# A change to a kernel

A Trainium2 kernel in raw Bass. Each change is traced through the code before it is run; then its result is given, and at the end why.

## The inputs

From the reference program:

~~~python
D_MODEL = 1024
BATCH = 1
SEQ = 256
DEPTH = 1
HEAD_DIM = 64
NSA_HEADS = 8
NSA_KV_HEADS = 2
NSA_GROUP = NSA_HEADS // NSA_KV_HEADS
SB_HEADS = 8
CMP_BLOCK = 32
CMP_STRIDE = 16
CMP_HIDDEN = HEAD_DIM
SEL_BLOCK = 64
SEL_TOPK = 16
WINDOW = 512
NSA_QBLOCK = 64
SB_QBLOCK = 128
N_BUCKETS = 32
MAX_DISTANCE = 128
D_FF = 4 * D_MODEL
EPS = 1e-6
FORCED_BONUS = 1e4
NEG_BLOCK = -1e9
NEG_LOGIT = -1e30
Q_A_W = NSA_HEADS * HEAD_DIM
KV_A_W = NSA_KV_HEADS * HEAD_DIM
GATE_A_W = NSA_HEADS * 3
SB_W = SB_HEADS * HEAD_DIM
IN_SPLITS = (Q_A_W, KV_A_W, KV_A_W, KV_A_W, KV_A_W, KV_A_W, KV_A_W, GATE_A_W, SB_W, SB_W, SB_W, D_MODEL, D_MODEL)
IN_WIDTH = Q_A_W + 6 * KV_A_W + GATE_A_W + 3 * SB_W + 2 * D_MODEL
MEM_LEN = 256
CHUNK = 128
SG_GROUPS = 8
SG_GROUP_DIM = 64
SG_WIDTH = SG_GROUPS * SG_GROUP_DIM
MLA_HEADS = 8
MLA_NOPE = 64
MLA_ROPE = 32
MLA_V = 64
MLA_QK = MLA_NOPE + MLA_ROPE
MLA_Q_RANK = 384
MLA_KV_RANK = 256
MLA_WIDTH = MLA_HEADS * MLA_V
MEM_HEADS = 4
COL_U = 0
def setup_inputs(seed=0):
    out = dict(first_inputs(seed))
    for name, value in second_inputs(seed + 1).items():
        if name != "x":
            out[name + "_2"] = value
    return out
def setup_inputs(seed=0):
    import zlib
    import numpy as np
    out = dict(_drawn_inputs(seed))
    spreads = {}
    factors = {'rel_bias': 3.27,
     'norm1_g': 8.0,
     'norm2_g': 5.325,
     'cmp_k_w1': 3.374,
     'cmp_k_w2': 3.211,
     'q_norm_g': 8.0,
     'k_norm_g': 8.0,
     'ffn1_norm_2': 2.901,
     'mix_norm_2': 2.846,
     'b_gate_2': 21.573,
     'sg_ln_g_2': 39.058,
     'sg_ln_b_2': 64.0,
     'mla_cq_norm_2': 8.0,
     'mla_ckv_norm_2': 8.0,
     'mla_q_norm_2': 8.0,
     'mla_k_norm_2': 8.0,
     'mem_norm_2': 8.0,
     'mem_q_norm_2': 8.0,
     'mem_k_norm_2': 8.0,
     'ffn2_norm_2': 10.623,
     'sg_b_2': 6.536}
    for name, (base, spread) in spreads.items():
        noise = np.random.default_rng([zlib.crc32(name.encode()), seed]).standard_normal(out[name].shape)
        drawn = base * np.exp(spread * noise) if base else spread * noise
        out[name] = __import__('jax').numpy.asarray(drawn.astype(out[name].dtype))
    for name, factor in factors.items():
        out[name] = (out[name] * factor).astype(out[name].dtype)
    return out
~~~

## The kernel

This version passes the check below. Parts that the changes do not touch are left out, as marked.

~~~python
from contextlib import ExitStack
import numpy as np
import concourse.bass as bass
from concourse import mybir
F32 = mybir.dt.float32
F32R = mybir.dt.float32r
I32 = mybir.dt.int32
ACT = mybir.ActivationFunctionType
ALU = mybir.AluOpType
AX = mybir.AxisListType
P = 128
T = 256
TT = T // P
D = 1024
KD = D // P
# ... lines 16 to 31 left out
SQ = 3
# ... lines 33 to 164 left out
MATRICES = ["ones", "ident", "halves", "neg_suffix", "neg_ones", "before", "not_before", "spread",
# ... lines 166 to 168 left out
def shape_constants():
# ... lines 170 to 173 left out
    m[MAT["ones"]] = 1
# ... lines 175 to 233 left out
def later_proj_names():
# ... lines 235 to 243 left out
    out += [f"cq{b}" for b in range(3)] + [f"ckv{b}" for b in range(2)] + ["kr"] + [f"qm{b}" for b in range(4)]
# ... lines 245 to 261 left out
def later_attn_names():
# ... lines 263 to 266 left out
    out += ["ss_cq", "ss_ckv"] + [f"ss_qm{b}" for b in range(3)] + ["sv0", "sv1", "ss_qm3"]
# ... lines 268 to 284 left out
def build(nc, stream, ada, c_d, x_t, mem_t, cols_d, mats_d, buckets_d, table_d, pos_d, cmp_w2_d,
# ... lines 286 to 288 left out
    with ExitStack() as ctx:
        def sb(name, shape, dt=F32):
            return ctx.enter_context(nc.sbuf_tensor(name, shape, dt))
        def sem(name):
            return ctx.enter_context(nc.semaphore(name))
# ... lines 294 to 300 left out
        def R(ap):
            return bass.AP(rounded_view[ap.tensor.name], ap.offset, ap.ap)
# ... lines 303 to 313 left out
        mod = sb("mod", [P, 48])
        mats = sb_split("mats", [P, len(MATRICES), P])
        ident_rounded = sb("ident_rounded", [P, P], F32R)
        cols = sb("cols", [P, N_COLS])
        half_bias = sb("half_bias", [P, 24])
        x = sb("x", [P, KD, T])
        u_both = sb_split("u", [P, 2 * KD, T])
        u, u_lo = u_both[:, 0::2, :], u_both[:, 1::2, :]
        body = sb_split("body", [P, 64, T])
        shared, wide = body[:, 0:32, :], body[:, 32:64, :]
        hidden, hidden_lo = body[:, 0::2, :], body[:, 1::2, :]
        raw, raw_lo = hidden[:, KF2:KF2 + KD, :], hidden_lo[:, KF2:KF2 + KD, :]
        pair_k = shared[:, 0:8, :]
        pair_q = shared[:, 8:16, :]
        bias = shared[:, 16:24, :]
        attn_a, attn_b = shared[:, 24:28, :], shared[:, 28:32, :]
        attn_c = bias[:, 0:4, :]
        k_squares = bias[:, 4:8, :]
        mem_hi, mem_lo = shared[:, 4:12, :], bias
        attn_a_lo1, attn_b_lo1 = pair_k[:, 0:4, :], pair_q[:, 4:8, :]
        attn_a_lo2, attn_c_lo2 = pair_q[:, 0:4, :], bias[:, 4:8, :]
        cmp_sb = attn_a[0:CMP_ROWS, 0, :].rearrange("p (w c) -> p w c", w=2)
        cmp_w2 = attn_a[:, 1, :].rearrange("p (w c) -> p w c", w=2)
        gates, merged = wide[:, 0:24, :], wide[:, 24:32, :]
# ... lines 338 to 343 stand in the diff
        part = sb("part", [P, 2, T])
        mem_k = sb("mem_k", [P, 4, T])
        mem_v = sb("mem_v", [P, TT, 512])
        qa = sb("qa", [P, 4, T])
        kcat = sb_split("kcat", [P, 2, 528])
        attn_b_lo2 = flat(kcat[:, :, :])[:, 0:1024].rearrange("p (b t) -> p b t", t=T)
        vcat = sb("vcat", [P, TT, 2, 2, P])
        cmp_exp = sb("cmp_exp", [P, 2, 16])
        cmp_turned = sb("cmp_turned", [P, 2, 16])
        cmp_k = sb("cmp_k", [P, 4, 16])
        pair_v = sb("pair_v", [P, TT, 8, P])
        bias_cmp = sb("bias_cmp", [P, 8, TT, N_CMP])
        lines = sb("lines", [P, 1024])
        buckets, bias_line, sg_b = lines[0:33, 0:512], lines[0:8, 512:1024], lines[0:1, :]
        vcmp = lines[:, 0:256].rearrange("p (s c) -> p s c", s=2)
        table = sb("table", [33, 8])
        gate_exp = sb("gate_exp", [P, TT, 24])
        gate_t = sb("gate_t", [P, 8, 6])
        sbw = flat(wide[:, 12:24, :]).rearrange("p (a b c) -> p a b c", a=2, b=4)
        logit = flat(wide[:, 24:32, :]).rearrange("p (a b) -> p a b", a=2)
        nsa_weights = [flat(wide[:, 28:32, :]), flat(wide[:, 24:28, :])]
        ada_flat = flat(ada_acc[:, :, :])
        latent_lo = wide[:, 24:29, :]
        latent = ada_flat[:, 0:1280].rearrange("p (b t) -> p b t", t=T)
# ... lines 368 to 383 left out
        spare += [flat(bias[:, 0:4, :]), flat(bias[:, 4:8, :]), flat(attn_b), flat(qa[:, :, :]), flat(mem_v[:, :, :])]
# ... lines 385 to 404 left out
        squares_ready, k_squares_ready = sem("squares_ready"), sem("k_squares_ready")
        raw_rounded, raw_ready = sem("raw_rounded"), sem("raw_ready")
        row_squares_ready, row_rinv_ready = sem("row_squares_ready"), sem("row_rinv_ready")
        row_gathering, row_gathered = sem("row_gathering"), sem("row_gathered")
        rinv_ready, normed = sem("rinv_ready"), sem("normed")
        u_normed, u_rounded, u_ready = sem("u_normed"), sem("u_rounded"), sem("u_ready")
        mod_ready, half_bias_ready = sem("mod_ready"), sem("half_bias_ready")
        gate_t_ready, tanh_ready = sem("gate_t_ready"), sem("tanh_ready")
        cmp_bounded, cmp_exp_ready, gate_exp_ready = sem("cmp_bounded"), sem("cmp_exp_ready"), sem("gate_exp_ready")
        cmp_rinv_ready, cmp_k_ready = sem("cmp_rinv_ready"), sem("cmp_k_ready")
        sb_log_ready, softplus_ready, sb_logits_ready = sem("sb_log_ready"), sem("softplus_ready"), sem("sb_logits_ready")
        logits_ready, weights_raw, weights_ready = sem("logits_ready"), sem("weights_raw"), sem("weights_ready")
        merged_raw, merged_rounded, merged_ready = sem("merged_raw"), sem("merged_rounded"), sem("merged_ready")
        silu_ready = sem("silu_ready")
        gate_scaled, half_copied = sem("gate_scaled"), sem("half_copied")
        def gated_before(before):
            return 0 if before == KF else KF2 - 1
        def halves_before(before):
            return KF - W1_WIDE + (0 if before == KF else 2 * KF2 - 2)
        mask_rounded = sem("mask_rounded")
        lines_cleared = sem("lines_cleared")
        hidden_raw, hidden_rounded, hidden_ready = sem("hidden_raw"), sem("hidden_rounded"), sem("hidden_ready")
        latent_ready, k_pe_ready = sem("latent_ready"), sem("k_pe_ready")
        rope_angle_ready, rope_ready = sem("rope_angle_ready"), sem("rope_ready")
        sg_var_ready, sg_dev_ready, sg_ln_ready = sem("sg_var_ready"), sem("sg_dev_ready"), sem("sg_ln_ready")
        sg_ready = sem("sg_ready")
# ... lines 431 to 436 stand in the diff
            b, k = where[name]
            eng.wait_ge(bank_full[b], k + 1)
        def evacuated(eng, name):
            b, k = where[name]
            eng.wait_ge(bank_free[b], k + 1)
        first_plain = [c[0] for c in stream_chunks()].index("cmp_k_w1") // SLOT
        split_slots = [n for n in range(n_slots) if not first_plain <= n < first_plain + 2 * CMP_CHUNKS // SLOT]
        nth_split = {n: q for q, n in enumerate(split_slots)}
        first_of_pool = nth_split[next(i for i, c in enumerate(stream_chunks()) if c[0] == "w_in" and c[2] == span(C_MB)) // SLOT]
        def by_pool(q):
            return False
        def splits_before(q, pool):
            return sum(by_pool(i) == pool for i in range(q))
        def gathered_blocks(row):
            return KD - 1
        slot_at = {"x_ss": 0, **{f"u{k}": 2 * k for k in range(KD)}}
        def ada_part(j):
            return slice(j * KD, (j + 1) * KD)
        def slot_weights(n):
            return ring[:, n % RING * SLOT * P:(n % RING + 1) * SLOT * P]
        def slot_round(q):
            return rounded[:, q % HALVES * SLOT * P:(q % HALVES + 1) * SLOT * P]
        def splitter(split):
# ... lines 460 to 465 left out
        def bank(name):
            return psum[where[name][0]]
        def free(ins, name):
            ins.then_inc(bank_free[where[name][0]], 1)
        def mat(name):
            return mats[:, MAT[name], :]
# ... lines 472 to 536 left out
        def _(pe):
            at = {"chunk": 0, "owed": 0, "squares": 0}
            def mm(out, lhs, rhs, start=False, stop=False):
                return nc.tensor.matmul(out, lhs, rhs, start=start, stop=stop, skip_group_check=True)
            def claim(name):
                b, k = where[name]
                if k:
                    pe.wait_ge(bank_free[b], k)
                return psum[b]
            def done(ins, name):
                ins.then_inc(bank_full[where[name][0]], 1)
                slot_at[name] = max(at["chunk"] - 1, 0) // SLOT
# ... lines 549 to 570 left out
            def project(name, k, rhs, ready=None):
                ps = claim(name)
# ... lines 573 to 581 left out
                done(ins, name)
            def project_wide(name, k, rhs, ready=None):
                ps = claim(name)
# ... lines 585 to 596 left out
                done(ins, name)
            def project_first(name, rhs, rounded, ready, before, halfway=None):
                ps = claim(name)
# ... lines 600 to 614 left out
                done(ins, name)
            def project_first_two(names, rhs, rounded, ready, before, halfway=None):
                hi, lo = rhs
                ps, weights, chunks = [claim(n) for n in names], [], []
# ... lines 619 to 641 left out
            def project_tokens(names, k, lhs, width, halfway=None, ready=None):
                ps = [claim(n) for n in names]
                hi, lo = lhs
                for i in range(k):
                    if halfway and i == k // 2:
                        halfway()
                    chunk = at["chunk"]
                    w_hi, w_lo = take(width // P)
                    if ready:
                        ready(i)
                    for t in range(TT):
                        at_t = slice(t * P, (t + 1) * P)
                        ins = mm(ps[t][:, 0:width], R(hi[:, i, at_t]), w_hi, i == 0)
                        if t == 0:
                            give_back(ins, chunk)
                        mm(ps[t][:, 0:width], R(hi[:, i, at_t]), w_lo)
                        ins = mm(ps[t][:, 0:width], R(lo[:, i, at_t]), w_hi, stop=i == k - 1)
                        if i == k - 1:
                            done(ins, names[t])
            def sum_squares(name, matrix, n=1):
                ps = claim("ss_" + name)
                for i in range(n):
                    q = at["squares"]
                    at["squares"] += 1
# ... lines 666 to 671 stand in the diff
                pe.wait_ge(latent_squares_summed, 1 if name == "cq" else 2)
                done(mm(ps[:, 0:T], mat("ones"), squares[:, (at["squares"] - n) % SQ, :], True, True), "ss_" + name)
            def sum_gathered(name, row):
                ps = claim(name)
                pe.wait_ge(row_gathered, row - ROW_1 + 1)
                n = gathered_blocks(row)
                mm(ps[:, 0:T], mat("ones"), row_squares[:, n - 1, :], True)
                for i in range(n, KD):
                    pe.wait_ge(row_squares_ready, row * KD + i + 1)
                    ins = mm(ps[:, 0:T], mat("ones"), row_squares[:, i, :], stop=i == KD - 1)
                done(ins, name)
            def sum_x_squares():
                ps = claim("x_ss")
                blocks = [*range(0, 2 * X_PAIRS, 2), *range(2 * X_PAIRS, KD)]
                for n, i in enumerate(blocks):
                    if n < X_PAIRS:
                        pe.wait_ge(x_pairs_summed, n + 1)
                    else:
                        pe.wait_ge(row_squares_ready, i + 1)
                    ins = mm(ps[:, 0:T], mat("ones"), merged[:, i, :], n == 0, n == len(blocks) - 1)
                done(ins, "x_ss")
            u_parts, hidden_parts, mem_parts = (u, u_lo), (hidden, hidden_lo), (mem_hi, mem_lo)
            def keep_warm(n):
                for _ in range(n):
                    mm(psum[WARM_BANK][:, 0:P], mat("ones"), mat("ones"), True, True)
            def spread_c():
                for n, h in enumerate(c_halves):
                    pe.wait_ge(c_silu_ready, n + 1)
                    done(mm(claim(f"c{n}")[:, 0:512], mat("ones"), c_rows[:, h], True, True), f"c{n}")
# ... lines 701 to 706 left out
            done(mm(claim("bias")[0:8, 0:512], table[:, :], buckets[:, :], True, True), "bias")
# ... lines 708 to 712 left out
            def first_tokens(names, k, w_hi, w_lo):
                for t, n in enumerate(names):
# ... lines 715 to 718 left out
                    if k == KD - 1 and len(names) > 1 and n.startswith("vsb"):
                        done(ins, n)
# ... lines 721 to 729 left out
            for n in FIRST_BANKS:
                if opens(n):
                    claim(n)
# ... lines 733 to 756 left out
            project("ga", KD, u_parts)
            project("ks", KD, u_parts)
            ps = claim("mem_ss")
            pe.wait_ge(mem_summed, 3)
            done(mm(ps[:, 0:T], mat("ones"), mem_squares[:, 0, :], True, True), "mem_ss")
            project("kw", KD, u_parts)
            pe.wait_ge(loaded["mats"], 16)
            sum_squares("ks", "halves")
            for b in range(4):
                project(f"qa{b}", KD, u_parts)
                sum_squares(f"qa{b - 1}" if b else "kw", "halves")
            pe.wait_ge(loaded["small"], 48)
            for w, n in enumerate("kv"):
                evacuated(pe, n + "c")
                if n == "v":
                    sum_squares("qa3", "halves")
                name = f"cmp_hid_{n}"
                ps = claim(name)
# ... lines 775 to 782 left out
                done(ins, name)
            def cmp_turn():
                for w, n in enumerate("kv"):
                    evacuated(pe, f"cmp_hid_{n}")
                    ps = claim(f"cmp_turn_{n}")
                    done(mm(ps[:, 0:2 * N_CMP], cmp_sb[:, w, :], mats[0:CMP_ROWS, MAT["spread"], 0:2 * N_CMP],
                            True, True), f"cmp_turn_{n}")
                evacuated(pe, "ga")
                ps = claim("ga_turn")
                for t in range(TT):
                    ins = mm(ps[:, t * 24:(t + 1) * 24], gate_raw[:, t * P:(t + 1) * P], mats[0:24, MAT["ident"], 0:24], t == 0, t == TT - 1)
                done(ins, "ga_turn")
            def cmp_out():
                evacuated(pe, "cmp_turn_k")
                ps = claim("cmp_out_k")
                done(mm(ps[:, 0:N_CMP], cmp_w2[:, 0, :], cmp_turned[:, 0, 0:N_CMP], True, True), "cmp_out_k")
                evacuated(pe, "cmp_turn_v")
                ps = claim("cmp_out_v")
                done(mm(ps[0:N_CMP, 0:P], cmp_turned[:, 1, 0:N_CMP], cmp_w2[:, 1, :], True, True), "cmp_out_v")
            def cmp_sum():
                evacuated(pe, "cmp_out_k")
                done(mm(claim("ss_cmp")[:, 0:N_CMP], mat("halves"), cmp_k[:, 1, 0:N_CMP], True, True), "ss_cmp")
            def sb_scores(b):
                evacuated(pe, f"kb{b}")
                evacuated(pe, f"qb{b}")
                heads = [(2 * b + s, own, claim(f"sbz{2 * b + s}")) for s, own in enumerate((LO, HI))]
                for h, own, ps in heads:
                    mm(ps[:, 0:T], pair_k[own, h, 0:P], pair_q[own, b, :], True)
                for h, own, ps in heads:
                    done(mm(ps[:, T:T + P], pair_k[own, h, P:T], pair_q[own, b, P:T], stop=True), f"sbz{h}")
            def sb_logits(h):
# ... lines 814 to 816 left out
                mm(ps[:, 0:T], mat("neg_suffix"), soft[:, 0:T])
                mm(ps[:, P:T], mat("neg_ones"), soft[:, T:T + P])
                mm(ps[:, T:T + P], mat("neg_suffix"), soft[:, T:T + P])
# ... lines 820 to 822 left out
                masks = R(mat("not_before")).unsqueeze(1).to_broadcast([P, 2, P])
                mm(diagonal, ident_rounded[:, :], masks, stop=True).then_inc(sb_logits_ready, 1)
            def pair_values(b, name, weights):
                ps = claim(name)
# ... lines 827 to 830 left out
                done(ins, name)
# ... lines 832 to 835 left out
            def nsa_scores(b):
# ... lines 837 to 840 left out
                for c in "ba":
                    for i, *_ in heads:
                        claim(f"nsa{i}{c}")
                for i, q0, q1, k in heads:
                    mm(bank(f"nsa{i}b")[:, 0:T], q1, both_tiles(k, 0), True)
                for i, q0, q1, k in heads:
                    done(mm(bank(f"nsa{i}b")[:, T:2 * T], q1, both_tiles(k, P), stop=True), f"nsa{i}b")
                for i, q0, q1, k in heads:
                    mm(bank(f"nsa{i}a")[:, 0:272], q0, k[:, 0:272], True)
                for i, q0, q1, k in heads:
                    done(mm(bank(f"nsa{i}a")[:, 272:288], q1, k[:, T:272], stop=True), f"nsa{i}a")
            def turn_block(ps, at_col, src):
                return nc.tensor.transpose(ps[:, at_col:at_col + P], src, mat("ident"))
            def nsa_turn(i):
                pe.wait_ge(weights_ready, i + 1)
                w = nsa_weights[i % 2]
                for t, c in enumerate("sw"):
                    turn_block(claim(f"nsat{i}{c}")[0:N_CMP], 384, w[:, 768 + 16 * t:768 + 16 * t + N_CMP])
                for br, c in enumerate("sw"):
# ... lines 860 to 863 left out
                    done(turn_block(ps, T, w[:, late + P:late + T]), f"nsat{i}{c}")
            def nsa_values(b):
                name = f"nsao{b}"
                ps = claim(name)
# ... lines 868 to 876 left out
                done(ins, name)
# ... lines 878 to 880 left out
            for h in range(8):
                project(f"ma{h}", KD, u_parts)
# ... lines 883 to 898 left out
            project("mb0", KD, u_parts)
            sb_values(3)
            def up_sb(m):
                project(f"up_sb{m}", 4, (attn_b, attn_b_lo1), (lambda i: evacuated(pe, f"sbo{i}")) if m == 0 else None)
            for i in range(8):
                if i:
                    project(f"mb{i}", KD, u_parts)
# ... lines 906 to 917 left out
            for m in range(KD):
# ... lines 919 to 921 left out
                if m - 1 in MEM_KEYS_AT:
                    sum_squares(f"mem_k{MEM_KEYS_AT[m - 1]}", "ones")
# ... lines 924 to 929 left out
            project_tokens(["mem_v0", "mem_v1"], KD, mem_parts, 512, lambda: sum_squares("mem_k3", "ones"))
            project_first_two(("w1_0", "w1_1"), u_parts, u_rounded, u_ready, ROW_1 * KD)
            for m in range(2, KF):
                (project_wide if m >= W1_WIDE else project)(f"w1_{m}", KD, u_parts)
            for m in range(KD):
                project_wide(f"w2_{m}", KF, hidden_parts, (lambda i: pe.wait_ge(hidden_ready, i + 1)) if m == 0 else None)
            def swiglu(p, row, before):
                project_first_two((f"{p}g0", f"{p}u0"), u_parts, u_rounded, u_ready, row * KD,
                                  lambda: sum_gathered(f"x{row - ROW_1 + 1}_ss", row))
                for m in range(1, KF2):
                    project_wide(f"{p}g{m}", KD, u_parts)
                    project_wide(f"{p}u{m}", KD, u_parts)
                for m in range(KD):
                    (project if row == ROW_4 and m == KD - 1 else project_wide)(
                        f"{p}d{m}", KF2, hidden_parts, (lambda i: pe.wait_ge(hidden_ready, before + i + 1)) if m == 0 else None)
            swiglu("f1", ROW_2, KF)
            raw_parts = (raw, raw_lo)
            project_first("cq0", raw_parts, raw_rounded, raw_ready, 0, lambda: sum_gathered("x3_ss", ROW_3))
            project("cq1", KD, raw_parts)
            project("cq2", KD, raw_parts)
            project_first("ckv0", u_parts, u_rounded, u_ready, ROW_3 * KD)
            project("ckv1", KD, u_parts)
            sum_added("cq", 3)
            project("kr", KD, u_parts)
# ... lines 954 to 968 stand in the diff
                    sum_squares(f"uq{h - 1}", "q_odd" if (h - 1) % 2 else "q_even")
            def sum_k_squares(b):
                for h in (2 * b, 2 * b + 1):
                    pe.wait_ge(k_squares_ready, h + 1)
                    done(mm(claim(f"ss_uk{h}")[:, 0:T], mat("ones"), k_squares[:, 2 * (h % 2) + b % 2, :], True, True),
                         f"ss_uk{h}")
            kv_latent = (latent[:, 3:5, :], latent_lo[:, 3:5, :])
            for b in range(RAW_GATES):
                project(f"uk{b}", 2, kv_latent, (lambda i: pe.wait_ge(latent_ready, 4 + i)) if b == 0 else None)
                if b == 0:
                    sum_squares("uq7", "q_odd")
                project(f"gate{b}", KD, u_parts)
                sum_k_squares(b)
            project_tokens(["uv0", "uv1"], 2, kv_latent, 512)
            for b in range(2):
                project(f"su{b}", KD, u_parts)
            def scores(i):
                if i < 8:
                    ps = claim(f"mla{i}")
                    mm(ps[:, 0:P], pair_q[:, i, 0:P], pair_k[:, i, 0:P], True)
                    done(mm(ps[:, P:384], pair_q[:, i, P:T], pair_k[:, i, :], stop=True), f"mla{i}")
                else:
                    h = i - 8
                    evacuated(pe, f"qm{h}")
                    evacuated(pe, f"mem_k{h}")
                    ps = claim(f"mem{h}")
                    mm(ps[:, 0:T], qa[:, h, 0:P], mem_k[:, h, :], True)
                    done(mm(ps[:, T:2 * T], qa[:, h, P:T], mem_k[:, h, :], stop=True), f"mem{h}")
            def turn(i):
                pe.wait_ge(weights_ready, 8 + i + 1)
                w = logit[:, 1 - i % 2, :]
                if i < 8:
                    ps = claim(f"mlat{i}")
                    for j in range(3):
                        ins = turn_block(ps, j * P, w[:, j * P:(j + 1) * P])
                    done(ins, f"mlat{i}")
                else:
                    ps = claim(f"memt{i - 8}")
# ... lines 1007 to 1010 left out
                    done(ins, f"memt{i - 8}")
# ... lines 1012 to 1015 left out
            def memory_values(h):
                w = turned[:, h % 2, 0, :]
                evacuated(pe, f"memt{h}")
                ps = claim(f"memo{h}")
                mm(ps[:, 0:T], mem_v[:, 0, h * P:(h + 1) * P], w[:, 0:T], True)
                done(mm(ps[:, 0:T], mem_v[:, 1, h * P:(h + 1) * P], w[:, T:2 * T], stop=True), f"memo{h}")
# ... lines 1022 to 1025 left out
            for b in range(2, 4):
                project(f"su{b}", KD, u_parts)
            def spatial(b, c):
                name = f"sg{b}{c}"
                ps = claim(name)
                mm(ps[:, 0:T], sg_v[:, c, b * P:(b + 1) * P], sg_w[:, 2 * b:2 * b + 2, :], True)
                done(mm(ps[:, 0:T], mat("ones"), lines[:, b * T:(b + 1) * T], stop=True), name)
            for i in range(12):
                if i < 10:
                    project(f"gate{2 * i + RAW_GATES}", KD, u_parts)
                    project(f"gate{2 * i + RAW_GATES + 1}", KD, u_parts)
# ... lines 1037 to 1040 left out
                else:
                    for m in range(KD):
# ... lines 1043 to 1048 left out
                        project(f"br_b{m}", 4, (attn_b, attn_b_lo2), (lambda i: evacuated(pe, f"mlao{i}")) if m == 0 else None)
# ... lines 1050 to 1070 left out
            for m in (0, 2, 4, 5):
                claim(f"mix2_{m}")
# ... lines 1073 to 1090 left out
        def _(pool):
# ... lines 1092 to 1098 left out
            def split_slot(q):
                pool.wait_ge(slot_rounded, q + 1)
                w = slot_weights(split_slots[q])
                pool.tensor_tensor(R(w), w, R(slot_round(q)), ALU.subtract).then_inc(slot_split_by_pool, 1)
# ... lines 1103 to 1162 left out
            gather_squares(ROW_1, "mix", lambda i: load_ada(ADA_MIX + i - 1, ADA_MIX + i))
            split_slots_until("mem_v1")
            load_ada(ADA_MIX + gathered_blocks(ROW_1) - 1, 48 - ADA_EARLY)
            pool.wait_ge(ada_summed, 48)
            pool.dma_start(sg_w[:, :, :], sg_w_d).then_inc(loaded["sg"], 16)
            pool.dma_start(sg_ln[:, :, :], sg_ln_d).then_inc(loaded["sg"], 16)
            pool.memset(lines[:, :], 0.0).then_inc(lines_cleared, 1)
            pool.wait_ge(lines_cleared, 1)
            pool.dma_start(sg_b, sg_b_d).then_inc(loaded["sg"], 16)
            pool.wait_ge(loaded["sg"], 48)
            pool.affine_select(out=sg_w[:, :, :], in_=sg_w[:, :, :], compare_op=ALU.is_ge, fill=0.0, base=0,
                               pattern=[[0, 8], [1, P]], channel_multiplier=-1).then_inc(sg_w_ready, 1)
            def add_latent_squares(first, n):
                q = first % SQ
                for i in range(1, n):
                    pool.wait_ge(squares_ready, first + i + 1)
                    if i > 1:
                        pool.wait_ge(latent_squares_adding, i - 1)
                    ins = pool.tensor_tensor(squares[:, q, :], squares[:, q, :], squares[:, (first + i) % SQ, :], ALU.add)
                    if i < n - 1:
                        ins.then_inc(latent_squares_adding, 1)
                ins.then_inc(latent_squares_summed, 1)
            for row, last in ((ROW_2, "w2_"), (ROW_3, "f1d"), (ROW_4, "mix2_")):
                gather_squares(row, last)
# ... lines 1187 to 1192 stand in the diff
            n_squares, n_rinv, n_row = [0], [0], [0]
            step = chain(act, act_step)
            a = nc.scalar.activation
            def round_slot(q, n):
                act.wait_ge(slot_full[n % RING], 16 * (n // RING + 1))
                if q >= HALVES:
                    act.wait_ge(slot_used, split_slots[q - HALVES] + 1)
                a(R(slot_round(q)), slot_weights(n), ACT.Copy).then_inc(slot_rounded, 1)
            ahead = splitter(round_slot)
            def output(name, reach=HALVES):
                ahead(name, reach)
                full(act, name)
            def taken(name):
                ahead(name)
                evacuated(act, name)
            def square(name):
                n = n_squares[0]
# ... lines 1210 to 1215 stand in the diff
                output("ss_" + name)
                free(a(log_ms[:, :], bank("ss_" + name)[:, 0:T], ACT.Ln, scale=1.0 / width, bias=col("eps")), "ss_" + name)
                taken("ss_" + name)
                if last_reader:
                    last_reader()
                a(rinv[:, n % 2, :], log_ms[:, :], ACT.Exp, scale=-0.5).then_inc(rinv_ready, 1)
                act.wait_ge(rinv_ready, n + 1)
            def row_square(dst, src, ready=None):
                for i in range(KD):
                    if ready:
                        ready(i)
                    a(dst[:, i, :], src[:, i, :], ACT.Square).then_inc(row_squares_ready, 1)
            def row_inv(name, reach=HALVES):
                n_row[0] += 1
                output(name, reach)
                free(a(log_ms[:, :], bank(name)[:, 0:T], ACT.Ln, scale=1.0 / D, bias=col("eps")), name)
                evacuated(act, name)
                a(row_rinv[:, :], log_ms[:, :], ACT.Exp, scale=-0.5).then_inc(row_rinv_ready, 1)
                act.wait_ge(row_rinv_ready, n_row[0])
            def round_row(row, hi, lo):
                for i in range(KD):
                    act.wait_ge(u_normed, (row - (row > ROW_2)) * KD + i + 1)
                    a(R(hi[:, i, :]), lo[:, i, :], ACT.Copy).then_inc(u_rounded, 1)
# ... lines 1239 to 1245 left out
            def copy(dst, name, src=None, reach=HALVES, **kw):
                output(name, reach)
                free(a(dst, bank(name)[:, 0:T] if src is None else src, ACT.Copy, **kw), name)
            def spread_heads(dst, name):
# ... lines 1250 to 1252 left out
                a(dst[:, :, 0, 0:HD], src[:, :, 0, :], ACT.Copy)
                free(a(dst[:, :, 1, HD:P], src[:, :, 1, :], ACT.Copy), name)
# ... lines 1255 to 1263 left out
            for k in range(KD):
# ... lines 1265 to 1269 left out
                if k == 0:
                    full(act, "bias")
                    free(a(bias_line, bank("bias")[0:8, :], ACT.Copy, scale=HD ** 0.5), "bias")
            for i in range(KD):
                act.wait_ge(loaded["mem" if i < KD // 2 else "mem_end"], 16)
                a(mem_squares[:, i, :], mem_n[:, i, :], ACT.Square).then_inc(row_squares_ready, 1)
# ... lines 1276 to 1278 left out
            for t in range(TT):
                src = bank(f"vsw{t}")[:, t * T:(t + 1) * T].rearrange("p (r s d) -> p r s d", r=2, d=HD)
                a(vcat[:, t, :, 0, 0:HD], src[:, :, 0, :], ACT.Copy)
                free(a(vcat[:, t, :, 1, HD:P], src[:, :, 1, :], ACT.Copy), f"vsw{t}")
            for t in range(TT):
                spread_heads(pair_v[:, t, :, :], f"vsb{t}")
            for w, n in enumerate(("kc", "vc")):
                output(n)
                for h, own in enumerate((LO, HI)):
                    for e, rr in enumerate((LO, HI)):
                        ins = a(kc_ext[rr, w, h, 0:T - e], bank(n)[own, w * T + e:(w + 1) * T], ACT.Copy)
                free(ins, n)
            def key_blocks(first):
                for b in (first, first + 1):
                    output(f"kb{b}")
                    ps = bank(f"kb{b}")[:, b % 2 * T:(b % 2 + 1) * T]
                    a(pair_k[LO, 2 * b, :], ps[LO, :], ACT.Copy)
                    free(a(pair_k[HI, 2 * b + 1, :], ps[HI, :], ACT.Copy), f"kb{b}")
            copy(gate_raw, "ga", bank("ga")[0:24, 0:T])
            key_blocks(0)
            square("ks")
            row_inv("mem_ss")
            square("kw")
            key_blocks(2)
            inv_rms("ks", HD, None)
            for b in range(4):
                square(f"qa{b}")
# ... lines 1306 to 1309 left out
            a(ident_rounded[:, :], mat("ident"), ACT.Copy).then_inc(mask_rounded, 1)
            a(R(mat("not_before")), mat("not_before"), ACT.Copy).then_inc(mask_rounded, 1)
# ... lines 1312 to 1340 left out
            for h in range(8):
# ... lines 1342 to 1352 left out
                if h == 1:
                    output("cmp_out_k")
                    a(cmp_k[:, 0, 0:N_CMP], bank("cmp_out_k")[:, 0:N_CMP], ACT.Copy)
                    free(a(cmp_k[:, 1, 0:N_CMP], bank("cmp_out_k")[:, 0:N_CMP], ACT.Square), "cmp_out_k")
# ... lines 1357 to 1359 left out
                    a(vcmp[0:N_CMP, 0, 0:HD], ps[0:N_CMP, 0:HD], ACT.Copy)
                    free(a(vcmp[0:N_CMP, 1, HD:P], ps[0:N_CMP, HD:P], ACT.Copy), "cmp_out_v")
# ... lines 1362 to 1371 left out
            for i in range(8):
# ... lines 1373 to 1376 left out
                for br, c in enumerate("sw"):
                    output(f"nsat{i}{c}")
                    ps = bank(f"nsat{i}{c}")
                    a(turned[:, i % 2, br, 0:384], ps[:, 0:384], ACT.Copy)
                    free(a(turned_c[0:N_CMP, i % 2, br, :], ps[0:N_CMP, 384:512], ACT.Copy), f"nsat{i}{c}")
# ... lines 1382 to 1384 left out
            def round_merged(before, lo, first=None, then=None):
                for m in range(KD):
# ... lines 1387 to 1393 left out
                    a(R(merged[:, m, :]), lo[:, m, :], ACT.Copy).then_inc(merged_rounded, 1)
# ... lines 1395 to 1398 left out
            def round_hidden(i):
                a(R(hidden[:, i, :]), hidden_lo[:, i, :], ACT.Copy).then_inc(hidden_rounded, 1)
            def memory_key_square(m):
                if m in MEM_KEYS_AT:
                    square(f"mem_k{MEM_KEYS_AT[m]}")
# ... lines 1404 to 1410 left out
            square("mem_k3")
# ... lines 1412 to 1417 left out
            def copy_half(dst, name):
                output(name)
                a(dst, bank(name)[:, T:2 * T], ACT.Copy).then_inc(half_copied, 1)
# ... lines 1421 to 1433 left out
            def round_and_square(last, i, gain):
                taken(f"{last}{i}")
                a(R(u[:, i, :]), x[:, i, :], ACT.Copy, scale=col(gain, i)).then_inc(u_rounded, 1)
                a(row_squares[:, i, :], x[:, i, :], ACT.Square).then_inc(row_squares_ready, 1)
# ... lines 1438 to 1448 left out
                        if m >= 2:
                            act.wait_ge(hidden_raw, before + m - 1)
                        copy_half(part[:, m % 2, :], f"{p}g{m}")
                        act.wait_ge(hidden_raw, before + m)
                        round_hidden(m - 1)
                        ahead(f"{p}u{m}")
                        act.wait_ge(gate_scaled, gated_before(before) + m)
                    a(part[:, m % 2, :], part[:, m % 2, :], ACT.Silu).then_inc(silu_ready, 1)
                    if m:
                        copy_half(hidden_lo[:, m, :], f"{p}u{m}")
                    else:
                        ahead(f"{p}u0")
                ahead(f"{p}u{KF2 - 1}")
                act.wait_ge(hidden_raw, before + KF2)
                round_hidden(KF2 - 1)
            swiglu("f1", KF)
            def round_raw(i):
                ahead(f"f1d{i}", HALVES + 1 if i < KD - 1 else HALVES)
                evacuated(act, f"f1d{i}")
                a(R(raw[:, i, :]), x[:, i, :], ACT.Copy, scale=col("mix_norm_2", i)).then_inc(raw_rounded, 1)
            for i in range(4):
                round_raw(i)
            ahead("f1d4")
# ... lines 1472 to 1477 stand in the diff
            def latent_block(i, name, gain, k):
                square(name)
                free(a(latent[:, i, :], bank(name)[:, 0:T], ACT.Copy, scale=col(gain, k)), name)
            for b in range(3):
                n_squares[0] += 1
                taken(f"cq{b}")
                a(squares[:, (n_squares[0] - 1) % SQ, :], latent[:, b, :], ACT.Square).then_inc(squares_ready, 1)
            inv_rms("cq", 384, lambda: taken("mem_k2"))
            latent_block(3, "ckv0", "mla_ckv_norm_2", 0)
            latent_block(4, "ckv1", "mla_ckv_norm_2", 1)
            output("kr")
            ps = bank("kr")
            for s in range(2):
                a(k_squares[HI, s, :], ps[HI, 0:T], ACT.Square, scale=0.5 ** 0.5)
# ... lines 1492 to 1503 stand in the diff
                copy(sg_v[:, t, :], f"sv{t}", bank(f"sv{t}")[:, :])
            square("uq0")
            for h in range(1, 8):
                square(f"uq{h}")
                inv_rms(f"uq{h - 1}", 96, lambda: taken(f"qm{h + 1}") if h < 3 else act.wait_ge(normed, h - 2))
            def k_square(b):
                output(f"uk{b}")
                ps = bank(f"uk{b}")
                a(k_squares[LO, b % 2, :], ps[LO, 0:T], ACT.Square).then_inc(k_squares_ready, 1)
                a(k_squares[HI, 2 + b % 2, :], ps[HI, 0:T], ACT.Square).then_inc(k_squares_ready, 1)
            k_square(0)
            inv_rms("uq7", 96, lambda: act.wait_ge(normed, 6))
            for b in range(RAW_GATES):
                copy(gates[:, b, :], f"gate{b}")
                for h in (2 * b, 2 * b + 1):
                    inv_rms(f"uk{h}", 96, lambda: act.wait_ge(normed, 7 + h))
                if b < RAW_GATES - 1:
                    k_square(b + 1)
            for t in range(TT):
                spread_heads(pair_v[:, t, :, :], f"uv{t}")
            nc.scalar.preload_act_table_set("gelu_and_others")
            for t in range(TT):
                evacuated(act, f"sv{t}")
# ... lines 1527 to 1535 left out
            def attend(i):
# ... lines 1537 to 1539 left out
                else:
# ... lines 1541 to 1548 left out
                    free(a(stats[:, i % 2, 3, 5:6], stats[:, i % 2, 1, 1:2], ACT.Copy), f"mem{i - 8}")
# ... lines 1550 to 1569 left out
            def round_mixed(i):
                evacuated(act, f"mix2_{i}")
                a(R(u[:, i, :]), x[:, i, :], ACT.Copy, scale=col("ffn2_norm_2", i)).then_inc(u_rounded, 1)
            def square_mixed(i):
                a(row_squares[:, i, :], x[:, i, :], ACT.Square).then_inc(row_squares_ready, 1)
# ... lines 1575 to 1586 left out
        def _(dve):
# ... lines 1588 to 1590 left out
            def split_slot(q, n):
# ... lines 1592 to 1595 left out
                v.tensor_tensor(R(w), w, R(slot_round(q)), ALU.subtract).then_inc(slot_split, 1)
# ... lines 1597 to 1603 left out
            def split_output(hi, lo, name):
                output(name)
                step(v.tensor_copy(R(hi), bank(name)[:, 0:T]))
                free(v.tensor_tensor(R(lo), bank(name)[:, 0:T], R(hi), ALU.subtract), name)
# ... lines 1608 to 1619 left out
            def norm_row(hi, lo, src, gain, row, shift=None, meanwhile=None):
# ... lines 1621 to 1626 left out
                for i in range(KD):
                    dve.wait_ge(u_rounded, row * KD + i + 1)
                    if shift is None:
                        ins = v.tensor_tensor(R(lo[:, i, :]), lo[:, i, :], R(hi[:, i, :]), ALU.subtract)
                    else:
                        ins = v.scalar_tensor_tensor(out=R(lo[:, i, :]), in0=lo[:, i, :], scalar=shift[:, i:i + 1],
                                                     in1=R(hi[:, i, :]), op0=ALU.add, op1=ALU.subtract)
# ... lines 1634 to 1652 left out
            v.memset(mat("ones"), 1.0).then_inc(ones_ready, 1)
# ... lines 1654 to 1676 left out
            def low_part_of_u(i):
                dve.wait_ge(u_rounded, ROW_X * KD + i + 1)
                v.scalar_tensor_tensor(out=R(u_lo[:, i, :]), in0=u_lo[:, i, :], scalar=mod[:, i:i + 1], in1=R(u[:, i, :]),
                                       op0=ALU.add, op1=ALU.subtract).then_inc(u_ready, 1)
# ... lines 1681 to 1721 left out
            before = mat("before")
# ... lines 1723 to 1734 left out
            for h in range(8):
# ... lines 1736 to 1771 left out
                if h and h % 2 == 0:
                    split_output(attn_b[:, h // 2 - 1, :], attn_b_lo1[:, h // 2 - 1, :], f"sbo{h // 2 - 1}")
# ... lines 1774 to 1814 left out
            split_output(attn_b[:, 3, :], attn_b_lo1[:, 3, :], "sbo3")
# ... lines 1816 to 1828 left out
            def rest_of_merged(n, m, lo):
                dve.wait_ge(merged_rounded, n + 1)
                v.tensor_tensor(R(lo[:, m, :]), lo[:, m, :], R(merged[:, m, :]), ALU.subtract).then_inc(merged_ready, 1)
            def rest_of_hidden(n, i):
                dve.wait_ge(hidden_rounded, n + 1)
                v.tensor_tensor(R(hidden_lo[:, i, :]), hidden_lo[:, i, :], R(hidden[:, i, :]), ALU.subtract).then_inc(hidden_ready, 1)
# ... lines 1835 to 1920 left out
            def add_and_split(last, gate, gain, row):
                def low_part(i):
                    dve.wait_ge(u_rounded, row * KD + i + 1)
                    v.scalar_tensor_tensor(out=R(u_lo[:, i, :]), in0=x[:, i, :], scalar=gain[:, i:i + 1], in1=R(u[:, i, :]),
                                           op0=ALU.mult, op1=ALU.subtract).then_inc(u_ready, 1)
# ... lines 1926 to 1958 left out
            def raw_low_part(i):
                dve.wait_ge(raw_rounded, i + 1)
                v.scalar_tensor_tensor(out=R(raw_lo[:, i, :]), in0=x[:, i, :], scalar=gains("mix_norm_2")[:, i:i + 1],
                                       in1=R(raw[:, i, :]), op0=ALU.mult, op1=ALU.subtract).then_inc(raw_ready, 1)
# ... lines 1963 to 2004 left out
            for first, n, last, sums, meanwhile in ((0, 3, "cq2", "ss_cq", "ckv1"), (3, 2, "ckv1", "ss_ckv", "qm0")):
# ... lines 2006 to 2008 left out
                for i in range(first, first + n):
# ... lines 2010 to 2018 left out
                    v.tensor_tensor(R(lo), lo, R(z), ALU.subtract).then_inc(latent_ready, 1)
            for b in range(4):
                normalise(f"qm{b}", [qa[:, b, :]], "mem_q_norm_2")
# ... lines 2022 to 2029 left out
            def mla_q_gain(h):
                dve.wait_ge(squares_ready, 19 + h + 1)
# ... lines 2032 to 2041 left out
            ahead("sv1", HALVES - 1)
# ... lines 2043 to 2062 left out
            def sg_norm():
# ... lines 2064 to 2066 left out
                for t in range(TT):
                    ahead("su3", HALVES + 2 * t)
                    s = sg_v[:, t, :]
                    step(v.tensor_scalar(s, s, sg_stat[:, t, 6:7], sg_stat[:, t, 9:10], ALU.subtract, ALU.mult))
                    step(v.tensor_tensor(s, s, sg_ln[:, 0, :], ALU.mult))
                    v.tensor_tensor(s, s, sg_ln[:, 1, :], ALU.add).then_inc(sg_ln_ready, 1)
            def logits(i):
# ... lines 2074 to 2076 left out
                if i < 8:
# ... lines 2078 to 2081 left out
                    v.scalar_tensor_tensor(out=w[:, 0:P], in0=ps[:, 0:P], scalar=scale, in1=mat("not_after"), op0=ALU.mult, op1=ALU.add)
                    v.tensor_scalar(w[:, P:T], ps[:, P:T], scale, None, ALU.mult)
                    free(v.scalar_tensor_tensor(out=w[:, T:384], in0=ps[:, T:384], scalar=scale, in1=mat("not_after"),
# ... lines 2085 to 2114 left out
            def spatial_output(b, c):
# ... lines 2116 to 2123 left out
                if c == TT - 1:
                    taken(name)
                    step(v.tensor_copy(R(attn_a[:, b, :]), attn_a_lo2[:, b, :]))
                    v.tensor_tensor(R(attn_a_lo2[:, b, :]), attn_a_lo2[:, b, :], R(attn_a[:, b, :]), ALU.subtract).then_inc(sg_ready, 1)
# ... lines 2128 to 2130 left out
            for i in range(12):
# ... lines 2132 to 2148 left out
                if i and i % 2 == 0 and i <= 8:
                    split_output(attn_b[:, i // 2 - 1, :], attn_b_lo2[:, i // 2 - 1, :], f"mlao{i // 2 - 1}")
# ... lines 2151 to 2172 left out
def lay_out(a):
# ... lines 2174 to 2209 left out
    table = np.concatenate([a["rel_bias"], np.ones((1, 8), np.float32)])
# ... lines 2211 to 2232 left out
~~~

## The check

Each version is built for the chip and then run in the instruction-level simulator with its race detector on. The run must end, and the outputs must be finite and agree with the reference within bounds. A version can fail by a data race, a semaphore race, a deadlock, NaN or inf, wrong values, a read of memory that it has not written, or a refusal by the build. The simulator fills memory that was never written with NaN and refuses most reads of bytes that still belong to an earlier tile. The race detector takes semaphore waits and drains, with what follows from them, as order. Queue order serves between TensorE's matmuls and transposes, except in the row-tile case below; on another engine it does not order a compute instruction's write after an earlier compute instruction's read, whatever the distance. It also counts as data races, when nothing orders them, two engines on one PSUM bank and 32-partition quadrant, reads included; two matmuls from different row tiles of one tiling mode into one bank and quadrant; and two Pool instructions in which different Q7 cores both read or both write the same 16 partitions, the cores being counted from each operand's start partition. A wait on an engine's compute instruction covers its earlier compute instructions. Most reads of SBUF or PSUM bytes last written under another tensor's name are refused, padding included.

## Change 1, to the kernel above

~~~diff
--- before.py
+++ after.py
@@ -338,6 +338,8 @@
         merged_lo1, merged_lo2 = wide[:, 16:24, :], pair_k
         mem_n, mem_squares, mem_n_lo = wide[:, 0:8, :], wide[:, 8:16, :], wide[:, 24:32, :]
         squares = sb("squares", [P, SQ, T])
+        qm_hi, qm_lo = attn_b[:, 0:2, :], attn_b[:, 2:4, :]
+        ones_rounded = ident_rounded
         log_ms = sb("log_ms", [P, T])
         rinv = sb("rinv", [P, 2, T])
         row_rinv = sb("row_rinv", [P, T])
@@ -431,6 +433,7 @@
         branches_added = sem("branches_added")
         gelu_ready, raw_gate_ready = sem("gelu_ready"), sem("raw_gate_ready")
         ones_ready = sem("ones_ready")
+        qm_hi_ready, qm_lo_ready, unit_ready = sem("qm_hi_ready"), sem("qm_lo_ready"), sem("unit_ready")
         latent_squares_adding, latent_squares_summed = sem("latent_squares_adding"), sem("latent_squares_summed")
         act_step, dve_step = sem("act_step"), sem("dve_step")
         def full(eng, name):
@@ -666,6 +669,15 @@
                     pe.wait_ge(squares_ready, q + 1)
                     ins = mm(ps[:, 0:T], mat(matrix), squares[:, q % SQ, :], i == 0, i == n - 1)
                 done(ins, "ss_" + name)
+            def sum_split(i):
+                ps = claim(f"ss_qm{i}")
+                at["squares"] += 1
+                if i == 0:
+                    pe.wait_ge(unit_ready, 1)
+                pe.wait_ge(qm_hi_ready, i + 1)
+                mm(ps[:, 0:T], ones_rounded[:, :], R(qm_hi[:, i % 2, :]), True)
+                pe.wait_ge(qm_lo_ready, i + 1)
+                done(mm(ps[:, 0:T], ones_rounded[:, :], R(qm_lo[:, i % 2, :]), stop=True), f"ss_qm{i}")
             def sum_added(name, n):
                 ps = claim("ss_" + name)
                 at["squares"] += n
@@ -954,15 +966,15 @@
             project("qm0", KD, u_parts)
             sum_added("ckv", 2)
             project("qm1", KD, u_parts)
-            sum_squares("qm0", "ones")
+            sum_split(0)
             project("qm2", KD, u_parts)
-            sum_squares("qm1", "ones")
+            sum_split(1)
             project("qm3", KD, u_parts)
-            sum_squares("qm2", "ones")
+            sum_split(2)
             evacuated(pe, "kr")
             pe.wait_ge(loaded["late_mats"], 16)
             done(mm(claim("kr_rot")[:, 0:T], mat("rotate"), kr[:, 0, :], True, True), "kr_rot")
-            project_tokens(["sv0", "sv1"], KD, u_parts, 512, lambda: sum_squares("qm3", "ones"))
+            project_tokens(["sv0", "sv1"], KD, u_parts, 512, lambda: sum_split(3))
             for h in range(8):
                 project(f"uq{h}", 3, (latent, latent_lo), (lambda i: pe.wait_ge(latent_ready, i + 1)) if h == 0 else None)
                 if h:
@@ -1187,6 +1199,11 @@
                 if row == ROW_3:
                     add_latent_squares(10, 3)
                     add_latent_squares(13, 2)
+                    for i in range(4):
+                        pool.wait_ge(squares_ready, 15 + i + 1)
+                        pool.wait_ge(qm_hi_ready, i + 1)
+                        pool.tensor_tensor(R(qm_lo[:, i % 2, :]), squares[:, (15 + i) % SQ, :], R(qm_hi[:, i % 2, :]),
+                                           ALU.subtract).then_inc(qm_lo_ready, 1)
             split_slots_until("f2d7")
         @block.scalar
         def _(act):
@@ -1210,6 +1227,9 @@
                 n_squares[0] += 1
                 output(name)
                 a(squares[:, n % SQ, :], bank(name)[:, 0:T], ACT.Square).then_inc(squares_ready, 1)
+            def square_split(i):
+                square(f"qm{i}")
+                a(R(qm_hi[:, i % 2, :]), bank(f"qm{i}")[:, 0:T], ACT.Square).then_inc(qm_hi_ready, 1)
             def inv_rms(name, width, last_reader):
                 n = n_rinv[0]
                 n_rinv[0] += 1
@@ -1472,6 +1492,7 @@
             act.wait_ge(rope_angle_ready, 1)
             a(rope[:, :, :], rope[:, :, :], ACT.Sin).then_inc(rope_ready, 1)
             nc.scalar.preload_act_table_set("natural_log_exp_and_others")
+            a(ones_rounded[:, :], mat("ones"), ACT.Copy).then_inc(unit_ready, 1)
             row_square(row_squares, x, lambda i: round_raw(i) if i >= 4 else None)
             row_inv("x3_ss")
             round_row(ROW_3, u, u_lo)
@@ -1492,12 +1513,12 @@
                 a(k_squares[LO, 2 + s, :], ps[LO, 0:T], ACT.Square, scale=0.5 ** 0.5)
             free(a(kr[:, 0, :], ps[:, 0:T], ACT.Copy, scale=col("mla_k_rope")), "kr")
             inv_rms("ckv", 256, lambda: taken("mem_k3"))
-            square("qm0")
-            square("qm1")
+            square_split(0)
+            square_split(1)
             inv_rms("qm0", P, lambda: act.wait_ge(latent_ready, 3))
-            square("qm2")
+            square_split(2)
             inv_rms("qm1", P, lambda: act.wait_ge(latent_ready, 5))
-            square("qm3")
+            square_split(3)
             inv_rms("qm2", P, lambda: taken("qm0"))
             inv_rms("qm3", P, lambda: taken("qm1"))
             for t in range(TT):
~~~

### Trace

1. Hunks in order.
 - Names: `qm_hi, qm_lo = attn_b[:, 0:2, :], attn_b[:, 2:4, :]`, that is body blocks 28,29 and 30,31; `ones_rounded = ident_rounded`. No allocation.
 - Three semaphores: `qm_hi_ready`, `qm_lo_ready`, `unit_ready`.
 - PE: `sum_split(i)` makes two F32R matmuls into the bank of `ss_qm{i}`.
 - PE: four `sum_squares("qm…")` calls become `sum_split`, in the same places.
 - Pool: four subtractions after the latent adds at ROW_3.
 - ACT: `square_split`, a second Square of bank `qm{i}` into `R(qm_hi)`.
 - ACT: a Copy of `mat("ones")` over `ident_rounded`, then `unit_ready`.
 - ACT: four `square` calls become `square_split`.

2. Do the indices agree? `add_latent_squares(10, 3)` takes squares 10 to 12, `(13, 2)` takes 13 and 14, so qm0 to qm3 are 15 to 18. DVE's `dve.wait_ge(squares_ready, 19 + h + 1)` confirms uq0 is 19. Pool waits `15 + i + 1` = 16..19 and reads slots 0, 1, 2, 0 with SQ = 3. ACT writes `n % SQ` with the same n, since `square_split` calls `square` once. On PE, `at["squares"] += 1` per call leaves 19 for uq0. The indices match.

3. Are the rounding operands legal? `R(ap)` looks up `rounded_view[ap.tensor.name]`. `body` is made by `sb_split`, and `R(hidden[:, i, :])` and `R(attn_a[:, b, :])` already go through that view. `ident_rounded` is F32R, and its new writer writes it under that name. Both matmul operands are F32R: ones stationary [128,128], moving [128,256], output 256 columns, within a bank. `qm_hi` and `qm_lo` are written through R and read through R, so their bytes change no name in between. Pool's operands (`squares`, body) are all SBUF; the Trainium skill bars GpSimd only from PSUM, and of the added instructions only ACT's read bank `qm{i}`. All Pool operands start at partition 0, so each core stays in its own 16 partitions.

4. Value: hi is F32R of the square, lo is square minus hi, and ones is exact. The first matmul has start=True and the second accumulates with stop, giving the sum of squares over 128 partitions, what `sum_squares(…, "ones")` gave. Nothing is lost beyond rounding of the small remainder.

5. Does replacing the identity hurt a reader? The printed reader is `mm(diagonal, ident_rounded[:, :], masks, stop=True)` in `sb_logits`, in the first attention. The later transposes use `mat("ident")`. The overwrite stands after `ahead("f1d4")` and the `evacuated(act, f"f1d{i}")` waits for i = 0..3. f1d0 is projected long after all `sb_logits`; DVE's evacuation follows PE's `full`, so PE's read of the old identity is finished before ACT writes. The new reader waits `unit_ready` 1. Some lines of PE are left out (for example 1012 to 1015), so a hidden late reader cannot be excluded, but none is printed.

6. Is the source `mat("ones")` ordered for ACT? Its writer is `v.memset(mat("ones"), 1.0).then_inc(ones_ready, 1)`. PE reads the same matrix for `x_ss` and many sums, and ACT waits on those banks' outputs. It is written and read under `mats`. PE's own wait on `ones_ready` is in an omitted line, but PE's earlier reads of this matrix, as for `x_ss`, depend on it.

7. Who held body 28..31 before? Those are hidden and hidden_lo blocks 14 and 15. Whether raw covers them depends on KF2, which is unprinted. If hidden: PE reads them in all `f1d` projections, and the cq and qm projections come later on PE. If raw: PE reads them in cq0..cq2, before `project("qm0", …)`. ACT's first write to qm_hi follows `output("qm0")`, so PE reads are over either way. ACT's own older read in `round_hidden` (a same-engine write after read, which queue order would not cover) incremented `hidden_rounded`; DVE waits that, then raises `hidden_ready`, PE waits it, and ACT later waits on PE's banks. `round_raw` runs the same loop through `raw_rounded` and `raw_ready`. Ordered by semaphores.

8. Who takes body 28..31 afterwards? `split_output(attn_b[:, i // 2 - 1, :], …, "mlao…")` on DVE waits a PE output far after `sum_split(3)`, and PE there waited `qm_lo_ready` 4, covering Pool's reads and writes. The spare list also contains `flat(attn_b)`; its printed neighbour `load_ada` ends with `pool.wait_ge(ada_summed, 48)` before ROW_2, but whether other users exist, or where `kr` and `rope` lie, stands in lines 368 to 383, left out.

9. Double buffering, run by hand.
 - i=0: ACT writes hi[0], Pool lo[0], PE reads both in `sum_split(0)`, issued after qm1.
 - i=1: hi[1], lo[1], fresh.
 - i=2: ACT reuses hi[0] after `output("qm2")`. PE projects qm2 after `sum_split(0)`, matmuls complete in program order by the Trainium skill's TensorE page, and that call waited `qm_lo_ready` 1, so Pool's read is over too. Pool reuses lo[0] after `qm_hi_ready` 3, which follows that same output.
 - i=3: `output("qm3")` follows `sum_split(1)` likewise.

 No reuse overtakes a reader.

10. The squares ring gained Pool readers. Square 18 reuses slot 0 of 15: `output("qm3")` follows `sum_split(0)`, hence Pool's first subtraction. Square 19 (uq0) reuses slot 1 of 16: `square("uq0")` follows PE's `sum_split(3)`, hence `qm_lo_ready` 4. Square 20 reuses 17 the same way. At the front, 15 reuses slot 0 of 12: PE's `sum_added("cq", 3)` waited `latent_squares_summed` before qm0. 16 reuses slot 1 of 13: `sum_added("ckv", 2)` stands before `project("qm1", …)`. 17 reuses slot 2 of 14, later still.

11. PSUM: ACT now reads bank `qm{i}` twice. Can DVE meet it? The inverse root comes from `inv_rms(f"qm{i}")`, later on ACT, and `normalise` on DVE needs that value; a wait on `rinv_ready` covers the earlier Square. Its body is omitted, yet ss_qm itself depends on `qm_hi_ready`.

12. Can it lock? PE `sum_split(0)` needs ACT's `square_split(0)`, which follows `inv_rms("ckv")`; that needs `sum_added("ckv")`, before qm1 on PE. Pool has finished the ckv add by then and waits only on qm0. ACT `inv_rms("qm0")` needs `sum_split(0)`, which needs nothing later than `square_split(0)`. `sum_split(3)` lies halfway in sv; `square_split(3)` needs `inv_rms("qm1")`, hence `sum_split(1)`, before qm3 on PE. Pool's next work, `gather_squares(ROW_4, "mix2_")`, is far later, and `by_pool` returns False, so no slot waits on Pool.

13. Each new semaphore has one incrementing engine and rising `wait_ge` values, so no ambiguity. Banks: `ss_qm{i}` is still claimed once in the same order and freed by the unchanged `inv_rms`.

14. No fault was met. The riskiest access is the reuse of hi[0] and lo[0] at i=2, closed by `output("qm2")` with `sum_split(0)` before it on PE. What remains is an unseen tenant of attn_b or reader of `ident_rounded`. The forecast is a pass.

Verdict before the run: it passes the check (chance of passing: 80 in 100).

### Result

The version passed the check.

## Why change 1 passed

A near version read memory that it had not written, or went out of bounds:

~~~text
RuntimeError: Attempt to read data for sbuf tensor body (id: 22) accessed memory that's potentially conflicting with
  - body_rounded_54 (line 299, 
~~~

From that version to this one:

~~~diff
--- before.py
+++ after.py
@@ -1203,5 +1203,5 @@
                         pool.wait_ge(squares_ready, 15 + i + 1)
                         pool.wait_ge(qm_hi_ready, i + 1)
-                        pool.tensor_tensor(R(qm_lo[:, i % 2, :]), squares[:, (15 + i) % SQ, :], qm_hi[:, i % 2, :],
+                        pool.tensor_tensor(R(qm_lo[:, i % 2, :]), squares[:, (15 + i) % SQ, :], R(qm_hi[:, i % 2, :]),
                                            ALU.subtract).then_inc(qm_lo_ready, 1)
             split_slots_until("f2d7")
~~~

The easiest place to break is the name under which Pool reads the high part. ACT writes it through the rounded view: `a(R(qm_hi[:, i % 2, :]), bank(f"qm{i}")[:, 0:T], ACT.Square)`. Those bytes of `body` then belong to the name that `R` gives. The check states the rule: most reads of bytes last written under another tensor's name are refused.

Pool's added subtraction takes `R(qm_hi[:, i % 2, :])` as its second input, so it reads under the name that ACT wrote. The near version differed only there: it had plain `qm_hi[:, i % 2, :]`, and the simulator refused a read "for sbuf tensor body" as conflicting with `body_rounded_54`. PE reads both halves through `R` as well, and Pool writes `R(qm_lo[:, i % 2, :])`.

Order holds too. Pool waits `squares_ready` 15 + i + 1 and `qm_hi_ready` i + 1. PE waits `qm_hi_ready` i + 1 before the first matmul and `qm_lo_ready` i + 1 before the second. The reuse of half 0 at i = 2 follows `output("qm2")`, and PE issues `project("qm2", KD, u_parts)` after `sum_split(0)`, which has waited for Pool's first subtraction.

The trace in hindsight. The forecast was right. Step 3 decided it: "`qm_hi` and `qm_lo` are written through R and read through R" is exactly what the near version broke. Step 14 ranked the reuse at i=2 as riskiest instead, a sound check but not the one the near run tested. Steps 5 and 8 rested partly on left-out lines: a late reader of `ident_rounded` and other tenants of `attn_b`. Step 7 did not know KF2 but covered both cases. Step 11 also leaned on the omitted body of `normalise`, and step 6 on an omitted wait for `ones_ready`. The pass settles these doubts for the simulator's checks only; a chip run was not run.

To carry over. When a change adds a reader on another engine to bytes written through a rounded view of a tensor, check that each new read uses that same view, besides checking the waits.
